# A change to a kernel

A Trainium2 kernel in raw Bass. Each change is traced through the code before it is run; then its result is given, and at the end why.

## The inputs

From the reference program:

~~~python
D_MODEL = 1024
BATCH = 1
SEQ = 256
DEPTH = 2
N_MIXERS = 2
N_A = (DEPTH + N_MIXERS - 1) // N_MIXERS
N_B = DEPTH // N_MIXERS
RWKV_HEAD = 64
RWKV_HEADS = D_MODEL // RWKV_HEAD
D_DECAY_LORA = max(32, int(round(1.8 * D_MODEL ** 0.5 / 32)) * 32)
D_AAA_LORA = max(32, int(round(1.8 * D_MODEL ** 0.5 / 32)) * 32)
D_MV_LORA = max(32, int(round(1.3 * D_MODEL ** 0.5 / 32)) * 32)
D_GATE_LORA = max(32, int(round(0.6 * D_MODEL ** 0.8 / 32)) * 32)
GN_EPS = RWKV_HEAD * 1e-5
ATT_HEADS = 16
ATT_HEAD_DIM = D_MODEL // ATT_HEADS
KV_LATENT = 128
IDX_HEADS = 8
IDX_DIM = 64
TOPK_MAX = 256
TOPK_DIV = 4
Q_BLOCK = 128
DSA_PROJ = ATT_HEADS * ATT_HEAD_DIM + KV_LATENT + IDX_HEADS * IDX_DIM + IDX_DIM + IDX_HEADS
REL_BUCKETS = 32
REL_MAX_DIST = 128
FFN_HIDDEN = -(-8 * D_MODEL // (3 * 256)) * 256
DEEPNORM_ALPHA = (2 * DEPTH) ** 0.25
DEEPNORM_BETA = (8 * DEPTH) ** -0.25
LN_EPS = 1e-5
DEPTH_2 = 4
N_MIXERS_2 = 3
N_FOX_LAYERS = (DEPTH_2 + 2) // 3
def setup_inputs(seed=0):
    out = dict(first_inputs(seed))
    for name, value in second_inputs(seed + 1).items():
        if name != "x":
            out[name + "_2"] = value
    return out
def setup_inputs(seed=0):
    import zlib
    import numpy as np
    out = dict(_drawn_inputs(seed))
    spreads = {}
    factors = {'rwkv_w1': 5.678,
     'rwkv_w2': 6.048,
     'rwkv_a1': 2.706,
     'rwkv_a2': 2.688,
     'rwkv_k_k': 5.525,
     'rwkv_k_a': 3.451,
     'rwkv_lnx_g': 4.338,
     'rwkv_lnx_b': 4.184,
     'dsa_kv_norm': 6.44,
     'fox_q_gain_2': 8.0,
     'fox_k_gain_2': 8.0,
     'gla_o_gain_2': 4.555,
     'gdn_o_gain_2': 5.702}
    for name, (base, spread) in spreads.items():
        noise = np.random.default_rng([zlib.crc32(name.encode()), seed]).standard_normal(out[name].shape)
        drawn = base * np.exp(spread * noise) if base else spread * noise
        out[name] = jnp.asarray(drawn.astype(out[name].dtype))
    for name, factor in factors.items():
        out[name] = (out[name] * factor).astype(out[name].dtype)
    return out
~~~

## The kernel

This version passes the check below. Parts that the changes do not touch are left out, as marked.

~~~python
from contextlib import ExitStack, contextmanager
import numpy as np
import concourse.bass as bass
from concourse import mybir
F32 = mybir.dt.float32
F32R = mybir.dt.float32r
U32 = mybir.dt.uint32
ALU = mybir.AluOpType
ACT = mybir.ActivationFunctionType
AX_X = mybir.AxisListType.X
P = 128
T = 256
# ... lines 13 to 15 left out
COLS = 512
# ... lines 17 to 51 left out
    where, at = {}, 0
# ... lines 53 to 56 left out
class Core:
    def __init__(self, nc, a, ctx):
# ... lines 59 to 64 left out
        self.at = base
        self.x = self.fixed("x_res", [P, NT, D])
        self.con = self.fixed("con", [P, ncon])
        self.cols = self.fixed("cols", [P, 384])
# ... lines 69 to 80 left out
        self.ps = ctx.enter_context(nc.psum_tensor("ps", [P, 8, COLS], F32))
# ... lines 82 to 111 left out
        at, w = self.where[name]
        return self.con[0:rows, at:at + w]
    def plan(self, name, w, blocks, direct=False):
        ktot = w.shape[0] // P
        job = []
        for cols in blocks:
            cols = cols if isinstance(cols, list) else [cols]
            width = sum(n for _, n in cols)
            blk = []
            for k0 in range(0, ktot, KG):
# ... lines 122 to 124 left out
                self.chunks.append(dict(g=g, slot=g % NRAW, direct=direct, idx=kind, k0=k0, nk=nk,
                                        width=width, w=w, cols=cols))
# ... lines 127 to 129 left out
    def landed(self, c):
        return 16 * sum(len(d["cols"]) for d in self.chunks[:c["g"] + 1] if d["slot"] == c["slot"])
    def issue(self, sp, upto):
        upto = min(upto, len(self.chunks))
        while self.issued < upto:
# ... lines 135 to 141 left out
            for c0, n in c["cols"]:
# ... lines 143 to 163 left out
    def keep_warm(self, n, bank=3, moving=None):
# ... lines 165 to 206 left out
        def sem(what):
            if what not in sems:
                sems[what] = nc.alloc_semaphore(f"{name}_{what}", num=self.numbers.pop(0))
            return sems[what]
# ... lines 211 to 219 left out
        self.eng, self.sem, self.n = eng, sem, 0
# ... lines 221 to 229 left out
CONV, LN_G, LN_B, ADA_B = 128, 192, 224, 256
SH1, SC1, GT1, SH2, SC2, GT2 = range(6)
class Ada:
    def __init__(self, core, at, items, sums, turn, turn_at=0):
        self.core, self.items = core, items
# ... lines 235 to 238 left out
        core = self.core
# ... lines 240 to 250 left out
        core = self.core
# ... lines 252 to 257 left out
        core = self.core
# ... lines 259 to 263 left out
    def dve_cols(self, dve, sem):
        core, nb = self.core, COLS // P
# ... lines 266 to 268 left out
        while n < len(self.items):
# ... lines 270 to 274 left out
            core.nc.vector.scalar_tensor_tensor(core.modc[:, l, nb * b:nb * b + w], self.turned[:, nb * n:nb * n + w], one(b),
                                                core.cols[:, ADA_B + 48 * l + nb * b:ADA_B + 48 * l + nb * b + w],
# ... lines 277 to 280 left out
def stage_begin(core, items, h):
    nc, a, ps = core.nc, core.a, core.ps
# ... lines 283 to 286 left out
    scale, bias = column(core, 0, SC1), column(core, 0, SH1)
    rest = [c for l, b in items for c in core.mod[l, b]][-2]["g"]
    with core.stage("begin") as (block, sem):
# ... lines 290 to 330 left out
        def _(act):
# ... lines 332 to 335 left out
            for i, n in enumerate((80, P, 96)):
                nc.scalar.copy(core.cols[:, i * P:i * P + n], ps[:, 2, i * P:i * P + n]).then_inc(sem("cols"), 1)
# ... lines 338 to 346 left out
        def _(dve):
# ... lines 348 to 351 left out
            dve.wait_ge(sem("cols"), 3)
# ... lines 353 to 361 left out
    def __init__(self, core, names, ahead=None):
        self.core = core
# ... lines 364 to 368 left out
        core.rings = self.hi, self.lo
# ... lines 370 to 372 left out
        self.at = {c["g"]: n for n, c in enumerate(self.chunks)}
# ... lines 374 to 390 left out
        self.core, self.split, self.src = core, split, src
        self.hi, self.lo = core.act_pair()
    def pe(self, pe, sem):
        nc, ps = self.core.nc, self.core.ps
# ... lines 395 to 419 left out
class Out:
    def __init__(self, core, tag, split, name, src, base=0, gate=None, tmp=None):
        self.core, self.tag, self.split, self.src, self.base, self.gate, self.tmp = core, tag, split, src, base, gate, tmp
# ... lines 423 to 428 left out
    def pe(self, pe, sem, between=None):
        core, s, y = self.core, self.split, self.src
        y.pe(pe, sem)
        core.mm_block(pe, self.job[0], s.hi, s.lo, y.hi, y.lo, lambda t: core.ps[:, self.bank(0, t), :], y.ready(pe, sem), between=y.between(pe, sem))
        if self.gate:
            cols = column(core, *self.gate)
            for h in range(2):
                for j in range(4):
                    k = 4 * h + j
                    r = core.nc.tensor.matmul(core.ps[:, 4 + h, j * P:j * P + P], cols[:, k:k + 1].broadcast_to([P, P]), core.c("ident"), start=True, stop=True)
# ... lines 439 to 456 left out
        core, nc = self.core, self.core.nc
# ... lines 458 to 471 left out
class Norm:
    def __init__(self, core, tag, out, name, at):
        self.core, self.tag, self.out, self.job, self.split = core, tag, out, core.jobs[name], out.split
# ... lines 475 to 489 left out
        core, nc, ps = self.core, self.core.nc, self.core.ps
# ... lines 491 to 496 left out
        core, s = self.core, self.split
# ... lines 498 to 501 left out
    def scaled_high(self, act, sem, scale, t, h):
        act.wait_ge(self.s(sem, "turn"), 2 * t + h + 1)
        for j in range(4):
            k = 4 * h + j
            r = self.core.nc.scalar.activation(self.hi[:, k, t * P:t * P + P], self.bank(t, h, j), ACT.Copy, scale=scale[:, k:k + 1])
# ... lines 507 to 541 left out
        self.scale = scale
# ... lines 543 to 583 left out
        self.ln, self.scale, self.after = ln, scale, after
# ... lines 585 to 636 left out
class Ln(Norm):
    def __init__(self, core, tag, out, name, ln, mod, at, after=None):
        super().__init__(core, tag, out, name, at + 16384)
        self.ln, self.mod, self.after = ln, mod, after
# ... lines 641 to 687 left out
    def dve(self, dve, sem):
        nc, core = self.core.nc, self.core
        l, i = self.ln
        ml, sh, sc = self.mod
        at = KD * (2 * l + i)
        self.out.dve(dve, sem)
        nc.vector.tensor_tensor(self.gs, core.cols[:, LN_G + at:LN_G + at + KD], column(core, ml, sc), ALU.mult).then_inc(self.s(sem, "gs"), 1)
        nc.vector.tensor_tensor(self.sc, core.cols[:, LN_B + at:LN_B + at + KD], column(core, ml, sc), ALU.mult).then_inc(self.s(sem, "gs"), 1)
# ... lines 696 to 707 left out
        nc, core = self.core.nc, self.core
# ... lines 709 to 721 left out
class Rest:
    def __init__(self, core, norm, dst, side, scaled, silu=None):
        self.core, self.norm, self.dst, self.side, self.scaled, self.silu = core, norm, dst, side, scaled, silu
# ... lines 725 to 731 left out
        core, s, x = self.core, self.split, self.norm
# ... lines 733 to 739 left out
    def act(self, act, sem):
# ... lines 741 to 743 left out
        at = 0
        for n, blk in enumerate(self.job):
# ... lines 746 to 749 left out
            for t in range(NT):
                scale = self.norm.rs[:, t:t + 1] if self.scaled else 1.0
                out, ps = self.dst(n, t), self.core.ps[:, self.bank(n, t), 0:w]
                if plain:
                    r = self.core.nc.scalar.activation(out[:, 0:plain], ps[:, 0:plain], ACT.Copy, scale=scale)
# ... lines 755 to 769 left out
        self.core, self.norm, self.hi, self.lo = core, norm, gh, gl
# ... lines 771 to 785 left out
        core, s, x = self.core, self.split, self.norm
# ... lines 787 to 798 left out
        nc, at = self.core.nc, self.split.first(self.job[0])
# ... lines 800 to 815 left out
        nc, at = self.core.nc, self.split.first(self.job[0])
# ... lines 817 to 837 left out
        self.core, self.src, self.banks = core, src, banks
        self.hi, self.lo = core.act_pair()
    def turn(self, pe, sem, t):
        core, nc, ps = self.core, self.core.nc, self.core.ps
# ... lines 842 to 864 left out
        core, s, c, y = self.core, self.split, self.list[m], self.src
# ... lines 866 to 875 left out
    def pe(self, pe, sem, between=None):
# ... lines 877 to 895 left out
def stage_seam(core, before, name, scale, at, dst, side, silu=None, ahead=None):
# ... lines 897 to 929 left out
def stage_ffn(core, l, before, name, dst, side, scale=None, at=None, silu=None, ahead=None, bias=None):
# ... lines 931 to 939 left out
    back = Out(core, "z", split, f"ffn_out{l}", Gated(core, ln, gh, gl, gy), 1, (l, GT2), tmp)
    if scale is None:
        norm = Ln(core, "n", back, name, (l, 1), (l + 1, SH1, SC1), lead, ln)
    else:
        norm = LnRms(core, "n", back, name, (l, 1), scale, at, ln)
    body = Rest(core, norm, dst, side, scale is not None, silu)
    with core.stage(f"{prev}_{name}") as (block, sem):
        @block.sync
        def _(sp):
# ... lines 949 to 951 left out
            core.issue(sp, back.job[0][0]["g"] + 1)
            norm.sync(sp, sem)
            core.issue(sp, body.job[0][0]["g"] + 1 + NRAW)
            sp.wait_ge(core.used, back.job[-1][-1]["idx"] + 1)
# ... lines 956 to 974 left out
def stage_last(core, before):
# ... lines 976 to 978 left out
    core.at_end = True
    with core.stage("last") as (block, sem):
        @block.sync
        def _(sp):
            dst = core.a["out"].rearrange("a (i p) d -> p (a i) d", p=P)
            core.issue(sp, out.job[-1][-1]["g"] + 1)
            for n, t in ((0, 0), (0, 1), (1, 0), (1, 1)):
                cols = slice(n * COLS, n * COLS + COLS)
                sp.wait_ge(out.s(sem, "x"), NT * n + t + 1)
                sp.dma_start(dst[:, t, cols], core.x[:, t, cols]).then_inc(core.stored, 16)
# ... lines 989 to 1011 left out
def mix(core, dve, sem, m, dx, h, xs):
    for k in range(KD):
        mu = core.cols[:, MU + m * KD + k:MU + m * KD + k + 1]
        core.nc.vector.scalar_tensor_tensor(xs[:, k, :], dx[:, k, :], mu, h[:, k, :], ALU.mult, ALU.add).then_inc(sem("xs"), 1)
def stage_rwkv_in(core, m, h, dx, xs, low_w):
    nc, a, ps = core.nc, core.a, core.ps
# ... lines 1018 to 1088 left out
def stage_rwkv_lora(core, m, w, h, dx, xs, low_w, at, items):
    nc, a, ps = core.nc, core.a, core.ps
# ... lines 1091 to 1104 left out
    with core.stage("rwkv_lora") as (block, sem):
# ... lines 1106 to 1139 left out
        def _(pe):
# ... lines 1141 to 1152 left out
            for i in range(3):
                pe.wait_ge(sem("low"), (1, 2, 4)[i])
                for t in range(NT):
                    tok = slice(t * P, t * P + P)
                    for c in range(2):
# ... lines 1158 to 1161 left out
                        cols = slice(c * COLS, c * COLS + COLS)
                        if i < 2:
                            r = nc.tensor.matmul(out, low[0:65, i, 0, tok], (a2, w2)[i][0:65, cols], start=True, stop=True)
                        else:
                            nc.tensor.matmul(out, low[:, 2, 0, tok], g2[:, 0, cols], start=True, stop=False)
                            r = nc.tensor.matmul(out, low[0:32, 2, 1, tok], g2[0:32, 1, cols], start=False, stop=True)
# ... lines 1168 to 1173 left out
        def _(act):
# ... lines 1175 to 1182 left out
            for u in range(12):
# ... lines 1184 to 1186 left out
                nc.scalar.activation(dst, ps[:, 4 + u % 4, :], ACT.Copy if i == 2 else ACT.Sigmoid).then_inc(sem("up_out"), 1)
# ... lines 1188 to 1198 left out
    nc, a, ps = core.nc, core.a, core.ps
# ... lines 1200 to 1258 left out
        at, top = m.free, w["top"]
# ... lines 1260 to 1276 left out
    nc, ps = core.nc, core.ps
# ... lines 1278 to 1706 left out
    at = m.free
# ... lines 1708 to 1721 left out
        self.core = core
# ... lines 1723 to 1741 left out
def stage_dsa_prepare(core, w, items):
    nc, a, ps = core.nc, core.a, core.ps
# ... lines 1744 to 1747 left out
    with core.stage("dsa_prepare") as (block, sem):
# ... lines 1749 to 1775 left out
        def _(act):
# ... lines 1777 to 1781 left out
            for b in range(7):
                act.wait_ge(sem("turn"), b + 1)
                frm = ps[:, b, :].rearrange("p (k t) -> p k t", t=T)
                if b < 4:
                    nc.scalar.activation(w["qt"][:, 2 * b:2 * b + 2, :], frm, ACT.Copy, scale=64 ** -0.5).then_inc(sem("out"), 1)
# ... lines 1787 to 1810 left out
    nc, ps = core.nc, core.ps
# ... lines 1812 to 1879 left out
    nc, ps = core.nc, core.ps
# ... lines 1881 to 1999 left out
    at = core.s0
# ... lines 2001 to 2011 left out
    at = keep
# ... lines 2013 to 2024 left out
    at = part
# ... lines 2026 to 2032 left out
def fox_sides(core, w, i):
    nc, a, ps = core.nc, core.a, core.ps
# ... lines 2035 to 2088 left out
    def squares(s):
        def fn(act, sem):
            act.wait_ge(sem("taken"), NT * (2 * s + 3))
            if s == 0:
                act.wait_ge(sem("gt"), 1)
                nc.scalar.activation(gains[:, 0:1], ps[:, 7, 0:1], ACT.Copy, scale=float(P ** -0.5)).then_inc(sem("gains"), 1)
# ... lines 2095 to 2140 left out
    def turned(s):
        def fn(act, sem):
            if s == 0:
                act.wait_ge(sem("gains"), 2)
            for b in range(KD // 2):
                act.wait_ge(sem("qk_turn"), s * KD // 2 + b + 1)
                nc.scalar.activation((w["qt"], w["kt"])[s][:, 2 * b:2 * b + 2, :], ps[:, 4 + b, :].rearrange("p (k t) -> p k t", t=T), ACT.Copy,
# ... lines 2148 to 2156 left out
class FoxMix(Mixer):
    def __init__(self, core, w):
        self.core, self.w = core, w
# ... lines 2160 to 2166 left out
        at = j * nk
# ... lines 2168 to 2176 left out
        core, t = self.core, self.units[n][0]
# ... lines 2178 to 2237 left out
        bank = 4 + n if t == 0 else 4
        copy(pt[:, n % 2, 0:t + 1, :, :].rearrange("p b h t -> p b (h t)"), self.core.ps[:, bank:bank + 1 + t, :]).then_inc(sem("pt"), 1)
    def dve(self, dve, sem, split):
# ... lines 2241 to 2251 left out
        def scaled(n):
# ... lines 2253 to 2257 left out
            cols = slice(g * COLS, g * COLS + COLS)
            nc.vector.tensor_tensor(o[:, t, cols].rearrange("p (h d) -> p h d", d=P),
# ... lines 2260 to 2262 left out
            nc.vector.tensor_tensor(o[:, t, cols], o[:, t, cols], w["z"][:, t, cols], ALU.mult).then_inc(sem("oz"), 1)
# ... lines 2264 to 2277 left out
def fox(core, layer, i, before):
    at = core.s0
# ... lines 2280 to 2296 left out
    scale = core.cols[:, NORM_W + layer * KD:NORM_W + layer * KD + KD]
# ... lines 2298 to 2311 left out
    nc, a, ps = core.nc, core.a, core.ps
# ... lines 2313 to 2408 left out
    nc, ps = core.nc, core.ps
# ... lines 2410 to 2428 left out
                pe.wait_ge(sem("at"), t + 1)
                if t:
                    pe.wait_ge(sem("state"), 2)
                for h in range(LH):
                    out = ps[:, 2 + 2 * t + h // 2, (h % 2) * LV:(h % 2) * LV + LV]
                    r = nc.tensor.matmul(out, at_[:, t, h, :], v[:, t, h * LV:h * LV + LV], start=True, stop=not t)
                    if t:
                        r = nc.tensor.matmul(out, qt[:, h, tok], state[:, h, :], start=False, stop=True)
                r.then_inc(sem("o_mm"), 1)
            core.keep_warm(13, 0)
        @block.scalar
        def _(act):
            nc.scalar.activation(w["z"][:, :, :], w["z"][:, :, :], ACT.Silu).then_inc(sem("z"), 1)
            for t in range(NT):
                act.wait_ge(sem("o_mm"), t + 1)
                for c in range(2):
                    nc.scalar.copy(o[:, t, c * COLS:c * COLS + COLS], ps[:, 2 + 2 * t + c, :]).then_inc(sem("o"), 1)
            act.wait_ge(sem("o"), 4)
            nc.scalar.activation(w["sq"][:, :, :].rearrange("p i d -> p (i d)"), o[:, :, :].rearrange("p i d -> p (i d)"), ACT.Square).then_inc(sem("sq"), 1)
        @block.gpsimd
        def _(pool):
            pool.wait_ge(sem("ms"), 1)
            nc.gpsimd.tensor_tensor(st[:, 8:16], st[:, 8:16], core.c("mhalf")[:, 0:8], ALU.pow).then_inc(sem("rstd"), 1)
        @block.vector
        def _(dve):
            link = Link(dve, sem("dve"))
            nc.vector.memset(at_[:, :, :, :], 0.0).then_inc(sem("zero"), 1)
            dve.wait_ge(sem("zero"), 1)
            for t in range(NT):
                dve.wait_ge(sem("gram"), t + 1)
                nc.vector.copy_predicated(at_[:, t, :, :], bc_out(core.c("tri"), LH).bitcast(U32),
                                          ps[:, t, :].rearrange("p (h t) -> p h t", t=P)).then_inc(sem("at"), 1)
            dve.wait_ge(sem("state_mm"), 1)
            for c in range(2):
                nc.vector.tensor_tensor(state[:, 2 * c:2 * c + 2, :], ps[:, 6 + c, :].rearrange("p (h d) -> p h d", d=LV),
                                        bc_in(w["across"][:, 2 * c:2 * c + 2], LV), ALU.mult).then_inc(sem("state"), 1)
            dve.wait_ge(sem("sq"), 1)
            by_head = lambda x: x[:, :, :].rearrange("p i (h j) -> p (i h) j", j=LV)
            link(nc.vector.reduce_sum(st[:, 0:8], by_head(w["sq"]), axis=AX_X))
            nc.vector.tensor_scalar(st[:, 8:16], st[:, 0:8], 1.0 / LV, RMS_EPS, ALU.mult, ALU.add).then_inc(sem("ms"), 1)
            dve.wait_ge(sem("rstd"), 1)
            link(nc.vector.tensor_tensor(by_head(o), by_head(o), bc_in(st[:, 8:16], LV), ALU.mult))
            dve.wait_ge(sem("gain"), 16)
            link(nc.vector.tensor_tensor(by_head(o), by_head(o), bc_out(rows[:, :], NT * LH), ALU.mult))
            dve.wait_ge(sem("z"), 1)
            link(nc.vector.tensor_tensor(o[:, :, :], o[:, :, :], w["z"][:, :, :], ALU.mult))
def gla(core, layer, i, before):
    at = core.s0
    w = {}
    def put(name, shape):
        nonlocal at
        w[name] = core.place(name, shape, at)
        at += -(-int(np.prod(shape[1:])) * 4 // 32) * 32
    put("proj", [P, NT, GLA_N])
    put("o", [P, NT, D])
    proj, wide = w["proj"], in_width(GLA_N)
    c0 = 0
    for name, n in (("gl", 16), ("q", COLS), ("k", COLS), ("v", D), ("z", D)):
        w[name] = proj[:, :, c0:c0 + n]
        c0 += n
    def dst(b, t):
        return proj[:, t, b * wide:min(b * wide + wide, GLA_N)]
    for name, shape in (("glt", [33, T]), ("up", [33, COLS]), ("la", [P, NT, COLS]), ("tmp", [P, NT, COLS]), ("ep", [P, NT, COLS]),
                        ("en", [P, NT, COLS]), ("across", [P, LH]), ("qt", [P, LH, T]), ("kt", [P, LH, T])):
        put(name, shape)
    part = at
    assert at + SOURCE_BYTES <= core.s1
    scale = core.cols[:, NORM_W + layer * KD:NORM_W + layer * KD + KD]
    stage_seam(core, before, f"gla_in{i}", scale, at, dst, gla_sides(core, w, i))
    at = part
    for name, shape in (("at", [P, NT, LH, P]), ("state", [P, LH, LV]), ("sq", [P, NT, D]), ("rows", [P, LV]), ("st", [P, 16])):
        put(name, shape)
    stage_gla_tiles(core, w, i)
    return f"gla_out{i}", w["o"]
QH = 4
VH = 8
CONV_N = 2 * QH * P + VH * P
GDN_N = CONV_N + VH * P + 2 * VH
CK = CONV_N // P
def gdn_sides(core, w, i):
    nc, ps = core.nc, core.ps
    u, ut, acc = w["u"], w["ut"], w["acc"]
    side = {}
# ... lines 2512 to 2518 stand in the diff
                    k = 4 * c + 2 * b + j
                    r = nc.tensor.transpose(ps[:, 4 + b, j * T + t * P:j * T + t * P + P], u[:, t, k * P:k * P + P], core.c("ident"))
            r.then_inc(sem("u_turn"), 1)
    def turned(act, sem, c):
        for b in range(2):
            act.wait_ge(sem("u_turn"), 2 * c + b + 1)
# ... lines 2525 to 2547 stand in the diff
    def back(pe, sem, c):
        pe.wait_ge(sem("silu"), c + 1)
        if c == 0:
            pe.wait_ge(sem("gc"), 4)
        if c:
            pe.wait_ge(sem("back"), 2 * c)
        for b in range(2):
            for j in range(2):
                for t in range(NT):
                    r = nc.tensor.transpose(ps[:, 6 + b, t * T + j * P:t * T + j * P + P], acc[:, c % 2, 2 * b + j, t * P:t * P + P], core.c("ident"))
            r.then_inc(sem("turn_back"), 1)
    def backed(act, sem, c):
        for b in range(2):
            act.wait_ge(sem("turn_back"), 2 * c + b + 1)
            at = (2 * c + b) * T
            nc.scalar.copy(u[:, :, at:at + T], ps[:, 6 + b, :].rearrange("p (i d) -> p i d", d=T)).then_inc(sem("back"), 1)
    def step(eng, c, first, last):
        def fn(e, sem):
            if c > 0 and last[0] is silu:
                silu(e, sem, c - 1)
            if c < 4:
                first(e, sem, c)
            if c > 0:
                last[-1](e, sem, c - 1)
        return fn
    def also(eng, n, fn):
        before = side.get((eng, n))
        def both(e, sem):
            if before is not None:
                before(e, sem)
            fn(e, sem)
        side[eng, n] = both
    for c in range(5):
        side["pe", c + 2] = step("pe", c, turn, (back,))
        side["act", c + 2] = step("act", c, turned, (silu, backed))
        if c < 4:
            side["dve", c + 2] = lambda dve, sem, c=c: conv(dve, sem, c)
    a, ab, st, g, sc, vec, sq = core.a, w["ab"], w["st"], w["g"], w["sc"], w["vec"], w["sq"]
    am, qk, rows = w["am"], w["qk"], w["row_bc"]
    small = lambda at: ps[:, 7, at:at + NT * VH].rearrange("p (i h) -> p i h", h=VH)
    by_head = lambda x: x.rearrange("p (h j) -> p h j", j=P)
    def vectors(sp, sem):
        sp.dma_start(vec[:, 0, :], a["gdn_a_log_2"][i:i + 1, :].broadcast_to([P, VH])).then_inc(sem("vec"), 16)
        sp.dma_start(vec[:, 1, :], a["gdn_dt_bias_2"][i:i + 1, :].broadcast_to([P, VH])).then_inc(sem("vec"), 16)
    def softplus(dve, sem):
        v = nc.vector
        dve.wait_ge(sem("vec"), 32)
        dve.wait_ge(sem("taken"), NT)
        v.tensor_tensor(sc[:, 0, :, :], ab[:, :, 0:VH], bc_out(vec[:, 1, :], NT), ALU.add).then_inc(sem("a"), 1)
        dve.wait_ge(sem("a"), 1)
        v.tensor_scalar(sc[:, 1, :, :], sc[:, 0, :, :], -1.0, None, ALU.mult).then_inc(sem("a"), 1)
        dve.wait_ge(sem("a"), 2)
        v.tensor_tensor(sc[:, 1, :, :], sc[:, 1, :, :], sc[:, 0, :, :], ALU.max).then_inc(sem("abs"), 1)
        v.tensor_scalar(sc[:, 2, :, :], sc[:, 0, :, :], 0.0, None, ALU.max).then_inc(sem("a"), 1)
    def logs(act, sem):
        act.wait_ge(sem("taken"), NT)
        nc.scalar.activation(w["beta"][:, :, :], ab[:, :, VH:2 * VH], ACT.Sigmoid).then_inc(sem("beta"), 1)
        act.wait_ge(sem("vec"), 32)
        act.wait_ge(sem("a"), 1)
        nc.scalar.activation(vec[:, 0, :], vec[:, 0, :], ACT.Exp).then_inc(sem("ea"), 1)
        act.wait_ge(sem("abs"), 1)
        nc.scalar.activation(sc[:, 1, :, :], sc[:, 1, :, :], ACT.Exp, scale=-1.0).then_inc(sem("e"), 1)
        act.wait_ge(sem("e"), 1)
        nc.scalar.activation(sc[:, 1, :, :], sc[:, 1, :, :], ACT.Ln, bias=core.c("ones")[:, 0:1]).then_inc(sem("e"), 1)
    def gate(dve, sem):
        v = nc.vector
        dve.wait_ge(sem("e"), 2)
        dve.wait_ge(sem("a"), 3)
        v.tensor_tensor(sc[:, 2, :, :], sc[:, 2, :, :], sc[:, 1, :, :], ALU.add).then_inc(sem("a"), 1)
        dve.wait_ge(sem("ea"), 1)
        dve.wait_ge(sem("a"), 4)
        v.scalar_tensor_tensor(g[:, :, :], sc[:, 2, :, :], -1.0, bc_out(vec[:, 0, :], NT), ALU.mult, ALU.mult).then_inc(sem("g"), 1)
        dve.wait_ge(sem("beta"), 1)
        v.tensor_scalar(w["nbeta"][:, :, :], w["beta"][:, :, :], -1.0, None, ALU.mult).then_inc(sem("nbeta"), 1)
    def cums(pe, sem):
        pe.wait_ge(sem("g"), 1)
        for t in range(NT):
            nc.tensor.matmul(ps[:, 7, 8 * t:8 * t + 8], core.c("tri"), g[:, t, :], start=True, stop=True)
            nc.tensor.matmul(ps[:, 7, 16 + 8 * t:24 + 8 * t], core.c("after"), g[:, t, :], start=True, stop=True)
            r = nc.tensor.matmul(ps[0:VH, 6, t * P:t * P + P], g[:, t, :], core.c("neg_tri"), start=True, stop=True)
        r.then_inc(sem("cums"), 1)
    def decays(act, sem):
# ... lines 2630 to 2632 left out
        nc.scalar.activation(w["ngc"][:, :, :], small(0), ACT.Copy, scale=-1.0).then_inc(sem("gc"), 1)
# ... lines 2634 to 2640 left out
        add = nc.gpsimd.tensor_tensor
# ... lines 2642 to 2671 left out
    def squares(act, sem):
        act.wait_ge(sem("back"), 4)
# ... lines 2674 to 2692 left out
    before = side["pe", 2]
# ... lines 2694 to 2724 left out
    nc, ps = core.nc, core.ps
# ... lines 2726 to 3033 left out
def gdn(core, layer, i, before):
    at = core.s0
# ... lines 3036 to 3057 left out
    put("ut", [P, 2, 4, T + 3])
    put("acc", [P, 2, 4, T])
    assert at + SOURCE_BYTES <= core.s1
    scale = core.cols[:, NORM_W + layer * KD:NORM_W + layer * KD + KD]
    w["row_bc"], w["sq"] = core.place("row_bc", [P, VH, T], at), core.place("sq", [P, NT, D], at + 8192)
    stage_seam(core, before, f"gdn_in{i}", scale, at, dst, gdn_sides(core, w, i))
    at = part
# ... lines 3065 to 3071 left out
def blocks(n, at=0):
# ... lines 3073 to 3082 left out
        core.mod[l, b] = core.jobs[f"ada{l}"][-1]
# ... lines 3084 to 3106 left out
        core = Core(nc, a, ctx)
# ... lines 3108 to 3110 left out
        before = rwkv(core, first, later)
        before = dsa(core, last, before)
# ... lines 3113 to 3140 left out
~~~

## The check

Each version is built for the chip and then run in the instruction-level simulator with its race detector on. The run must end, and the outputs must be finite and agree with the reference within bounds. A version can fail by a data race, a semaphore race, a deadlock, NaN or inf, wrong values, a read of memory that it has not written, or a refusal by the build. The simulator fills memory that was never written with NaN and refuses most reads of bytes that still belong to an earlier tile. The race detector takes semaphore waits and drains, with what follows from them, as order. Queue order serves between TensorE's matmuls and transposes, except in the row-tile case below; on another engine it does not order a compute instruction's write after an earlier compute instruction's read, whatever the distance. It also counts as data races, when nothing orders them, two engines on one PSUM bank and 32-partition quadrant, reads included; two matmuls from different row tiles of one tiling mode into one bank and quadrant; and two Pool instructions in which different Q7 cores both read or both write the same 16 partitions, the cores being counted from each operand's start partition. A wait on an engine's compute instruction covers its earlier compute instructions. Most reads of SBUF or PSUM bytes last written under another tensor's name are refused, padding included.

## Change 1, to the kernel above

~~~diff
--- before.py
+++ after.py
@@ -2512,7 +2512,7 @@
     def turn(pe, sem, c):
         pe.wait_ge(sem("taken"), NT * (c + 2))
         if c:
-            pe.wait_ge(sem("ut"), 2 * c)
+            pe.wait_ge(sem("newest"), 4 * c)
         for b in range(2):
             for j in range(2):
                 for t in range(NT):
@@ -2525,23 +2525,27 @@
             if c >= 2:
                 act.wait_ge(sem("acc"), 4 * (c - 1))
             nc.scalar.copy(ut[:, c % 2, 2 * b:2 * b + 2, 3:3 + T], ps[:, 4 + b, :].rearrange("p (k t) -> p k t", t=T)).then_inc(sem("ut"), 1)
+            if c >= 2:
+                act.wait_ge(sem("turn_back"), 2 * (c - 1))
+            for j in range(2):
+                k = 2 * b + j
+                tap = core.cols[:, CONV + 3 * CK + 4 * c + k:CONV + 3 * CK + 4 * c + k + 1]
+                nc.scalar.activation(acc[:, c % 2, k, :], ps[:, 4 + b, j * T:j * T + T], ACT.Copy, scale=tap).then_inc(sem("newest"), 1)
     def conv(dve, sem, c):
         if c == 0:
             nc.vector.memset(ut[:, :, :, 0:3], 0.0).then_inc(sem("pad"), 1)
             dve.wait_ge(sem("pad"), 1)
-        if c >= 2:
-            dve.wait_ge(sem("back"), 2 * (c - 1))
-        for j in range(4):
+        for j in range(3):
             for k in range(4):
                 at = CONV + j * CK + 4 * c + k
-                tap = core.cols[:, at:at + 1]
                 if j == 0:
+                    dve.wait_ge(sem("newest"), 4 * c + k + 1)
                     dve.wait_ge(sem("ut"), 2 * c + k // 2 + 1)
-                    nc.vector.tensor_scalar(acc[:, c % 2, k, :], ut[:, c % 2, k, 0:T], tap, None, ALU.mult).then_inc(sem("taps"), 1)
                 else:
-                    dve.wait_ge(sem("taps"), 12 * c + 4 * (j - 1) + k + 1)
-                    r = nc.vector.scalar_tensor_tensor(acc[:, c % 2, k, :], ut[:, c % 2, k, j:j + T], tap, acc[:, c % 2, k, :], ALU.mult, ALU.add)
-                    r.then_inc(sem("acc") if j == 3 else sem("taps"), 1)
+                    dve.wait_ge(sem("taps"), 8 * c + 4 * (j - 1) + k + 1)
+                r = nc.vector.scalar_tensor_tensor(acc[:, c % 2, k, :], ut[:, c % 2, k, j:j + T], core.cols[:, at:at + 1],
+                                                   acc[:, c % 2, k, :], ALU.mult, ALU.add)
+                r.then_inc(sem("acc") if j == 2 else sem("taps"), 1)
     def silu(act, sem, c):
         act.wait_ge(sem("acc"), 4 * c + 4)
         nc.scalar.activation(acc[:, c % 2, :, :], acc[:, c % 2, :, :], ACT.Silu).then_inc(sem("silu"), 1)
~~~

### Trace

1. Hunks in order.
   - `turn` (PE): for c > 0 the wait moves from `ut` >= 2c to `newest` >= 4c. It guards PSUM banks 4 and 5.
   - `turned` (ACT): after each copy into `ut` there is, for c >= 2, a wait `turn_back` >= 2(c-1). Two Copy activations then read bank 4+b and write `acc[:, c % 2, 2b+j, :]`, with tap column `CONV + 3*CK + 4c + k`, incrementing the new semaphore `newest`.
   - `conv` (DVE): the wait on `back` goes and j runs 0..2. The `tensor_scalar` goes, every step is a `scalar_tensor_tensor` onto `acc`, and the `taps` arithmetic becomes 8c + 4(j-1) + k + 1. `acc` is incremented at j == 2.

2. Is the arithmetic the same convolution? Before, j = 0..3 used `ut[..., j:j + T]` with column `CONV + j*CK + 4c + k`. At j = 3 the window is `3:3 + T`, exactly what the copy from PSUM filled. The new activation multiplies that same PSUM data by the j = 3 tap. `turn` writes transposes to `j*T + t*P`, so channel block k = 2b+j occupies `j*T : j*T + T`, which is what the activation reads. CONV_N = 1024 + 1024 = 2048 and CK = 16. For c = 3, k = 3 the column is 128 + 48 + 15 = 191, the last before LN_G = 192. Taps 0..2 remain on DVE. Only the order of the fp32 sum changes.

3. Is the new ACT operand legal? `scale=tap` is a [P, 1] SBUF operand; the Trainium skill, in "ScalarE: Activation LUTs", says scale may be an immediate or a per-partition pointer operand. `scaled_high` already uses `ACT.Copy` with `scale=scale[:, k:k + 1]`. The source is [P, 256] in PSUM and the destination [P, 256] in SBUF, both at partition 0. The tap bytes come from `stage_begin`, where the copy for i = 1 fills columns 128 to 255.

4. Semaphore values on DVE.
   - c = 0: ACT increments `newest` in order k = 0, 1 (b = 0), then 2, 3 (b = 1). DVE waits 1, 2, 3, 4 and `ut` 1, 1, 2, 2.
   - `taps`: j = 0 gives 1..4; j = 1 waits 1..4 and gives 5..8; j = 2 waits 5..8 and increments `acc` to 4.
   - c = 2: `newest` waits 9..12, `taps` starts at 16, j = 1 waits 17..20, j = 2 waits 21..24, `acc` reaches 12.
   - c = 3: `newest` ends at 16, `taps` at 32, `acc` at 16.
   `silu` waits 4c + 4, unchanged and matching.

5. The first DVE step reads what ACT wrote in `acc`. Is it written on trip 0? `newest` >= 4c + k + 1 names the very activation for that k, so there is no NaN from unwritten bytes. The pad columns 0..2 come from the memset, with the `pad` wait behind it. For later chunks only `3:3 + T` is rewritten.

6. The removed `back` wait protected `acc` slot c % 2 against PE still reading chunk c-2. Who orders that now? At c = 2, `back(0)` transposes out of slot 0 and raises `turn_back` to 2. ACT waits `turn_back` >= 2(2-1) = 2 before the first new write. At c = 3 it waits 4, which is `back(1)` finished. DVE follows through `newest`. The wait reaches the last transpose of chunk c-2, not only its first bank.

7. Could the ACT write overtake an earlier ACT or DVE access to the same slot? ACT's own `silu(c-2)` reads and writes slot c % 2; `back(c-2)` waited `silu` >= c-1 before the transposes that `turn_back` counts, which orders it. The DVE steps of chunk c-2 are behind `acc` >= 4(c-1), the unchanged wait before the `ut` copy. At c = 2 that is 4, all of conv(0), so `ut` slot 0 is also no longer being read.

8. Banks 4 and 5 are now read twice per chunk. Can PE overwrite too soon? `turn(c)` waits `newest` >= 4c. At c = 1 the value 4 is the last activation of chunk 0, issued on ACT after both copies. A wait on an engine's compute instruction covers its earlier compute instructions, so copies and scaled reads are both done. At c = 3 it waits 12, all of chunk 2. Within a chunk, the `u_turn` wait 2c + b + 1 precedes both reads of bank 4+b, and PE is then filling the other bank.

9. Does a cycle of waits appear? `step` on ACT runs `silu(c-1)`, `turned(c)`, `backed(c-1)`; PE runs `turn(c)`, `back(c-1)`.
   - Step 0: PE turns, ACT copies and scales, with no `turn_back` wait.
   - Step 1: PE waits `newest` 4, met; DVE finishes conv(0) from `newest` 4; ACT does `silu(0)` and `turned(1)`. PE `back(0)` runs, and `backed(0)` waits `turn_back` 1 and 2.
   - Step 2: `turned(2)` wants `turn_back` 2, already consumed by `backed(0)`. It adds no new condition.
   - Step 3: `turned(3)` wants 4, already consumed by `backed(1)` in step 2.
   - Step 4: only `silu(3)`, `back(3)` and `backed(3)`.
   PE's `newest` wait at step c depends on ACT step c-1 only. No cycle among the printed lines.

10. Adjacent DVE instructions: each updates another k, and the same `acc[..., k, :]` is revisited only after a `taps` wait on its previous write. The first update for k at j = 0 follows ACT's `newest`. No same-engine read-after-write is left open.

11. The neighbours on ACT: `silu(c-1)` works on the other slot from `turned(c)`. `backed` reads banks 6 and 7 and writes `u`; `turn(c)` reads `u` in columns of chunk c, while `backed(c-1)` writes those of chunk c-1. The change touches none of that.

12. After chunk 3, does another user of banks 4 and 5 wait only on `ut`? The remaining side functions at 2674 to 2724 are left out. `cums` uses banks 6 and 7. The printed lines show no such user. Likewise the list behind `self.numbers.pop(0)` is not printed, so whether one more semaphore fits cannot be counted here.

13. Weighing: no printed line gives a fault. The riskiest new access is ACT's early write of `acc[:, c % 2, k, :]` at c = 2 and 3, closed by `act.wait_ge(sem("turn_back"), 2 * (c - 1))`. The double reading of banks 4 and 5 is closed by `pe.wait_ge(sem("newest"), 4 * c)`. What remains is a hidden bank user or semaphore limit. The forecast is that the version passes.

Verdict before the run: it passes the check (chance of passing: 86 in 100).

### Result

The version passed the check. It also gave the right result on a Trainium2 chip.

## Why change 1 passed

A near version failed with a data race:

~~~text
PsumBankConflict: PSUM bank conflict (core 0): PE WRITE(ps) and the earlier Activation READ(ps) both use PSUM bank 5, partitions 0-31, and nothing orders them: the earlier instruction is Activation instruction #689 and engine PE is only synchronized with Activation instructions through #687.
Prior Instruction I-10317 : ACT Activation out=[dt.float32@acc_189_9554_set+768:[[2048, 128], [1, 256]]] in=[dt.float32@ps_set+2816:[[4096, 128], [1, 256]], 0, dt.float32@cols_51_set+179:[[384, 128], [1, 1]], 0] func=ActivationFunctionType.Copy  update:S[gla_out0_gdn_in0_newest]++1
[cut]
~~~

From that version to this one:

~~~diff
--- before.py
+++ after.py
@@ -2513,5 +2513,5 @@
         pe.wait_ge(sem("taken"), NT * (c + 2))
         if c:
-            pe.wait_ge(sem("ut"), 2 * c)
+            pe.wait_ge(sem("newest"), 4 * c)
         for b in range(2):
             for j in range(2):
~~~

The easiest place to break is PE's reuse of PSUM banks 4 and 5. The change gives each bank later readers: after the copy into `ut`, two `nc.scalar.activation(acc[:, c % 2, k, :], ps[:, 4 + b, ...` instructions read the same bank. `turn(c)` overwrites both banks, and `pe.wait_ge(sem("newest"), 4 * c)` makes it wait for the last of those reads. ACT's earlier instructions are covered by that wait.

The near version kept `pe.wait_ge(sem("ut"), 2 * c)`. Its message fits chunk 0. Source `ps_set+2816` is 5 * 512 + 256, so bank 5 and j = 1. `acc...+768` is slot 0, k = 3, and `cols...+179` is 128 + 48 + 3, so c = 0. This is the last scaled read, #689. PE is synchronized only through #687, which by the code's order is the second `ut` copy, two instructions earlier. The PE write is likely in `turn(1)`; the message does not name its chunk.

The deciding rule, that two engines on one bank and 32-partition quadrant must be ordered, comes from the check's text and the message. The Trainium skill's PSUM page describes the same collision as a hardware error.

The other removed guard, DVE's `back` wait, is replaced by ACT's `turn_back` wait ahead of the `acc` write.

The trace in hindsight. The forecast was right. Step 8 decided it, by placing the last `newest` increment after both copies and both pairs of bank reads; it names the wait that the near version lacked. Steps 6 and 7 close the reuse of the `acc` slots.

Step 8 has one false detail: "PE is then filling the other bank". That holds for b = 0 only. After the b = 1 transposes PE goes on to `back(c - 1)` in banks 6 and 7 (at c = 0 `step` calls no `back`), and for c < 3 bank 4 is next filled in `turn(c + 1)`, behind `newest`.

Step 12 rested on left-out lines. The pass settles for this version both of its doubts, a hidden user of banks 4 and 5 and room for one more semaphore.

To carry over. When a change adds a second reader of a PSUM bank after an existing one, check that the wait before the bank's next overwrite counts the new last reader, and not only the first copy out of the bank.
